# A change to a kernel

A Trainium2 kernel in raw Bass. Each change is traced through the code before it is run; then its result is given, and at the end why.

## The inputs

From the reference program:

~~~python
D_MODEL = 1024
BATCH = 1
SEQ = 256
DEPTH = 2
N_MEM = 256
HEAD_DIM = 64
N_MEM_HEADS = 4
MEM_WIDTH = N_MEM_HEADS * HEAD_DIM
CONV_WIDTH = D_MODEL - MEM_WIDTH
CONV_K = 3
N_Q_HEADS = CONV_WIDTH // HEAD_DIM
N_KV_HEADS = 4
GROUP = N_Q_HEADS // N_KV_HEADS
Q_WIDTH = N_Q_HEADS * HEAD_DIM
KV_WIDTH = N_KV_HEADS * HEAD_DIM
A_PROJ = 3 * CONV_WIDTH + MEM_WIDTH
B_PROJ = Q_WIDTH + MEM_WIDTH
WINDOW = 128
BLOCK = 128
REL_BUCKETS = 32
REL_MAX_DIST = 128
D_FF = ((8 * D_MODEL + 3 * 256 - 1) // (3 * 256)) * 256
N_A = DEPTH // 2
N_B = DEPTH - N_A
EPS = 1e-5
N_MIXERS = 2
N_ML_LAYERS = (DEPTH + 1) // 2
N_NSA_LAYERS = DEPTH // 2
RMS_EPS = 1e-6
LN_EPS = 1e-6
NEG_INF = -1e30
ML_INNER = 2 * D_MODEL
ML_HEADS = 4
ML_DH = ML_INNER // ML_HEADS
ML_CONV = 4
ML_QKV_BLK = 4
ML_NBLK = ML_INNER // ML_QKV_BLK
ML_CHUNK = 64
NSA_HEADS = 16
NSA_GROUPS = 4
NSA_HPG = NSA_HEADS // NSA_GROUPS
NSA_DK = 64
NSA_DV = 64
NSA_INNER = NSA_HEADS * NSA_DV
ROPE_DIM = NSA_DK // 4
def setup_inputs(seed=0):
    out = dict(first_inputs(seed))
    for name, value in second_inputs(seed + 1).items():
        if name != "x":
            out[name + "_2"] = value
    return out
def setup_inputs(seed=0):
    import zlib
    import numpy as np
    out = dict(_drawn_inputs(seed))
    spreads = {}
    factors = {'kv_norm': 3.934,
     'b_sinks': 6.75,
     'mem_norm': 7.967,
     'ml_conv_b_2': 3.077,
     'ml_ln_w_2': 5.395,
     'ml_skip_2': 8.0,
     'nsa_norm_2': 8.0,
     'nsa_b_gate_2': 8.0,
     'nsa_cmp_pe_2': 4.659,
     'final_norm_2': 2.957}
    for name, (base, spread) in spreads.items():
        noise = np.random.default_rng([zlib.crc32(name.encode()), seed]).standard_normal(out[name].shape)
        drawn = base * np.exp(spread * noise) if base else spread * noise
        out[name] = __import__('jax').numpy.asarray(drawn.astype(out[name].dtype))
    for name, factor in factors.items():
        out[name] = (out[name] * factor).astype(out[name].dtype)
    return out
~~~

## The kernel

This version passes the check below. Parts that the changes do not touch are left out, as marked.

~~~python
from contextlib import ExitStack
import numpy as np
import concourse.bass as bass
from concourse import mybir
F32 = mybir.dt.float32
F32R = mybir.dt.float32r
ALU = mybir.AluOpType
ACT = mybir.ActivationFunctionType
AX_X = mybir.AxisListType.X
P = 128
T = 256
D = 1024
KC = D // P
HD = 64
CONV_CH = 6
DFF = 2816
FC = DFF // P
# ... lines 18 to 21 left out
ML_HEADS = 4
ML_CH = 16
# ... lines 24 to 70 left out
FG = FC // 2
# ... lines 72 to 84 left out
Z_EARLY = (ML_CH - 2, ML_CH - 1)
Z_LATE = ML_CH - 2
def _ml_bank(e):
# ... lines 88 to 90 left out
    return ({Z_EARLY[0]: 3, Z_EARLY[1]: 7, Z_LATE - 2: 0, Z_LATE - 1: 5}.get(c)
            if c >= Z_LATE - 2 else 5 + c if c < 2 else 4 if c == 3 else (5, 3)[c % 2])
PM = _plan([("x", c) for c in range(3)] + [("z", c) for c in Z_EARLY] + [("x", c) for c in range(3, ML_CH)]
           + [("z", c) for c in range(Z_LATE)], _ml_bank)
PM_OUT = _plan([("out", c) for c in range(ML_CH)], [])
# ... lines 96 to 107 left out
Y_ML = Y_FFN1 + FG
Y_N = Y_ML + ML_CH
Y_OF_PAIR = [Y_A_SLOTS.index(6), Y_A_SLOTS.index(7)] + [Y_B + i for i in range(8)] + [Y_N + i for i in range(8)]
S_FFN0, S_FFN1, S_ML = 0, FC, 2 * FC
M_ML = CONV_CH
M_N = M_ML + ML_CH
# ... lines 114 to 126 left out
def build(nc, xT, x_d, memT, stream, cols_d, ident_d, causal_d, bias_d, swamask_d, rope_d, perm_d, sel_d, bd_d, mlw_d,
          gsel_d, gatew_d, w1_d, w2_d, rows_d, out):
    with ExitStack() as ctx:
# ... lines 130 to 139 left out
        def place(name, at, shape, dt=F32):
            return nc.alloc_sbuf_tensor_at(name, shape, dt, offset=base + at)
# ... lines 142 to 148 left out
        hxa_at = region(16384)
        hxa = place("hxa", hxa_at, [P, KC, 2, T], F32R)
# ... lines 151 to 190 left out
        F = region(12 * 384 * 4)
# ... lines 192 to 213 left out
        biasm = place("biasm", F, [P, 12, 384])
        swamask = place("swamask", Dr + 4096, [P, 384])
        grow1 = place("grow1", C + 12288, [P, D])
        xg = place("xg", C, [P, 2, D])
        mlw = place("mlw", C, [P, 2112])
        bdc = mlw[:, 0:192].rearrange("p (m r) -> p m r", r=4)
        wkr = mlw[:, 192:448].rearrange("p (c s r) -> p c s r", s=4, r=4)
        wifr = mlw[:, 448:1984].rearrange("p (m j r) -> p m j r", j=8, r=4)
        blkmask = mlw[:, 1984:2112].rearrange("p (b s) -> p b s", s=4)
        m4 = place("m4", C + 8448, [P, ML_CH, 4])
        g8 = place("g8", C + 8704, [P, 3 * ML_CH, 8])
        mbd = place("mbd", A + 8192, [P, ML_CH, P])
        bdv = place("bdv", F, [P, ML_CH, P])
        xpad = place("xpad", F + 8192, [P, 4, T + 3])
        gsel = place("gsel", F + 12352, [64, 36])
        cacc = place("cacc", C + 16384, [P, T])
        xconv = place("xconv", B, [P, ML_CH, T])
        mq = place("mq", C, [P, ML_CH, T])
        skipx = place("skipx", Dr, [P, ML_CH, T])
        mvt = place("mvt", E, [P, 2, ML_CH * P])
        g_f = place("g_f", A, [4, T])
        g_i = place("g_i", A + 1024, [4, T])
        g_n = place("g_n", A + 2048, [4, T])
        g_e = place("g_e", A + 3072, [4, T])
        g_F = place("g_F", A + 4096, [4, T])
        g_g = place("g_g", A + 5120, [4, T])
        g_M = place("g_M", A + 6144, [4, T])
        g_em = place("g_em", A + 7168, [4, T])
        h_s = place("h_s", A + 8192, [P, 2, 384])
        h_em = place("h_em", A + 8192 + 3072, [P, 2, T])
        h_r = place("h_r", A + 8192 + 5120, [P, T])
        h_a = place("h_a", A + 8192 + 6144, [P, T])
        h_t = place("h_t", A + 8192 + 7168, [P, T])
        h_sq = place("h_sq", F, [P, 4, T])
        h_w = place("h_w", F + 4096, [P, 2, 512])
        zlo = place("zlo", xsq_at, [P, 8, T])
# ... lines 250 to 257 stand in the diff
        nq = place("nq", Dr, [P, 8, T])
        nqr = place("nqr", Dr + 8192, [P, 8, T])
        ks = place("ks", E, [P, 2, T])
        kw = place("kw", E + 2048, [P, 2, T])
        vs = place("vs", E + 4096, [P, 2, T])
        vw = place("vw", E + 6144, [P, 2, T])
        kraw = place("kraw", E + 8192, [P, 2, T])
        vraw = place("vraw", C + 9216, [P, 2, T])
        glog = place("glog", E + 12800, [48, T])
        rt = place("rt", E + 10240, [P, T])
        h1 = place("h1", E + 11264, [P, 2, 4 * NCMP])
        n_y = place("n_y", E + 11776, [P, T])
        n_e = place("n_e", E + 12800, [P, 2, T])
        kcmp = place("kcmp", E + 14848, [P, 2, NCMP])
        vx = place("vx", E + 8192, [P, 2, 2, 2, HD])
        cs = place("cs", E + 14976, [P, 2, 4, NCMP])
        csum = place("csum", E + 15456, [P, 2, 4])
        ccoef = place("ccoef", E + 15488, [P, 2, 4])
        nprob = place("nprob", C, [P, 3, 768])
        npT = place("npT", C + 9216, [P, 2, 1024])
        pc = place("pc", xsq_at, [P, 2, P])
        ps = ctx.enter_context(nc.psum_tensor("ps", [P, 8, 512], F32))
        def col(name, i=0, n=1, rows=slice(0, P)):
            if name == "final1*ml":
                return gain2[:, i:i + 1]
            a = COLS[name][0] + i
            return cols[rows, a:a + n]
        landed = [sem(f"landed{i}") for i in range(RAW)]
        xT_landed = [sem(f"xT_landed{i}") for i in range(4)]
        x_landed, grow1_landed, grow2_landed = sem("x_landed"), sem("grow1_landed"), sem("grow2_landed")
        mem_landed, cols_landed, ident_landed, consts_landed, bias_landed, bd_landed, mlw_landed, w1_landed = (
            sem(n) for n in ("mem_landed", "cols_landed", "ident_landed", "consts_landed", "bias_landed", "bd_landed",
                             "mlw_landed", "w1_landed"))
        wh_ready, wl_ready, unit_done, proj_taken = (
            sem(n) for n in ("wh_ready", "wl_ready", "unit_done", "proj_taken"))
# ... lines 293 to 303 left out
        silu_ready, prod_ready, yhi_ready, y_ready, acc_done = (
            sem(n) for n in ("silu_ready", "prod_ready", "yhi_ready", "y_ready", "acc_done"))
# ... lines 306 to 309 left out
        conv_ready, xconv_ready, qk_ready, qk_copied, v_done, vmean_ready, skip_ready, mbd_ready, gw8_ready, gw8_zeroed = (
            sem(n) for n in ("conv_ready", "xconv_ready", "qk_ready", "qk_copied", "v_done", "vmean_ready",
                             "skip_ready", "mbd_ready", "gw8_ready", "gw8_zeroed"))
# ... lines 313 to 320 left out
        ml_summed, ml_den_ready, ml_squared, ml_sq_summed, ml_var_ready, ml_std_ready, ml_normed, ml_done = (
            sem(n) for n in ("ml_summed", "ml_den_ready", "ml_squared", "ml_sq_summed", "ml_var_ready",
                             "ml_std_ready", "ml_normed", "ml_done"))
# ... lines 324 to 333 left out
        def z_of(c):
            if c < 2:
                return zpre[:, c, :]
            return zlo[:, c, :] if c < 8 else zhi[:, c - 8, :]
# ... lines 338 to 379 left out
        def _(pe):
# ... lines 381 to 386 left out
            def project_to(u, s, bank, free, hx, first=None):
                if free is not None:
                    pe.wait_ge(proj_taken, free)
# ... lines 390 to 398 left out
            def project_tokens(c, hx):
                if c.free:
                    pe.wait_ge(proj_taken, c.free)
# ... lines 402 to 480 left out
            def out_unit(k, out_plan, y0, slots, b, plan):
                if k == 0:
                    pe.wait_ge(exp_ready, b)
                    pe.wait_ge(proj_taken, max(c.n for c in plan.values()) + 1)
                pe.wait_ge(y_ready, y0 + k + 1)
# ... lines 486 to 492 left out
            def scores(t):
# ... lines 494 to 496 left out
                pe.wait_ge(proj_taken, NEEDS[kind, layer, c])
# ... lines 498 to 526 left out
            def values(t):
                kind, layer, c = PAIRS[t]
                pe.wait_ge(pT_copied, t + 1)
                if t >= 1:
                    pe.wait_ge(y_ready, Y_OF_PAIR[t - 1] + 1)
                if kind == "mem" and layer == 0:
                    pe.wait_ge(proj_taken, PA["V", 0].n + 1)
# ... lines 534 to 546 left out
            def ffn(plan, f, rnd, y0, hs):
# ... lines 548 to 575 left out
                def group(g, i=None):
# ... lines 577 to 584 left out
                    pe.wait_ge(y_ready, at(y0 + g + 1, 2))
# ... lines 586 to 641 left out
            for c in range(ML_CH + 3):
                if c < ML_CH:
                    project(PM["x", c], hxa, 48 if c == 0 else None)
                elif c < ML_CH + 2:
                    project(PM["z", c - ML_CH], hxa)
                if c == 2:
                    project(PM["z", Z_EARLY[0]], hxa)
                    rrow(ROW_ML, 0)
                    project(PM["z", Z_EARLY[1]], hxa)
                    pe.wait_ge(bd_landed, 16)
                    pe.wait_ge(mbd_ready, 1)
                    pe.wait_ge(gw8_ready, 1)
                    pe.wait_ge(proj_taken, PM["z", Z_EARLY[1]].n + 1)
                if c >= 3:
                    chunk(c - 3)
            def ml_scores(h):
                pe.wait_ge(qk_copied, 4 * h + 4)
                if h >= 2:
                    pe.wait_ge(ml_weighed, h - 1)
                for c in range(4):
                    pe.matmul(ps[:, h % 2, 0:T], xconv[:, 4 * h + c, 0:P], mq[:, 4 * h + c, :], start=(c == 0),
                              stop=(c == 3))
                for c in range(4):
                    mm = pe.matmul(ps[:, h % 2, T:T + P], xconv[:, 4 * h + c, P:T], mq[:, 4 * h + c, P:T],
                                   start=(c == 0), stop=(c == 3))
                mm.then_inc(ml_scored, 1)
            def ml_rows(h):
                if h >= 1:
                    pe.wait_ge(ml_rows_copied, h)
                pe.matmul(ps[:, 2, 0:T], sel4[:, h, :], g_M[:], start=True, stop=True)
                pe.matmul(ps[:, 2, T:2 * T], sel4[:, h, :], g_em[:], start=True, stop=True).then_inc(ml_rows_made, 1)
            pe.wait_ge(qk_copied, ML_CH)
            ml_scores(0)
            pe.wait_ge(gq_copied, 1)
            pe.wait_ge(gsel_landed, 16)
            pe.matmul(ps[0:36, 3, 0:T], gsel[:], gq[:], start=True, stop=True).then_inc(gsum_ready, 1)
            ml_scores(1)
            project(PM["z", 2], hxa)
            pe.wait_ge(g_ready, 1)
            for st in range(2):
                mm = pe.transpose(ps[:, 3, T + 4 * st:T + 4 * st + 4], g_g[0:4, st * P:st * P + P], ident[0:4, 0:4])
            mm.then_inc(g_turned, 1)
            project(PM["z", 3], hxa)
            pe.wait_ge(v_centred, ML_HEADS)
            pe.wait_ge(g_em_ready, 1)
            pe.wait_ge(gcol_ready, 1)
            def ml_values(h):
# ... lines 689 to 695 stand in the diff
                for c in range(4):
                    o = 6 + c // 2
                    a = c % 2 * T
                    v = slice((4 * h + c) * P, (4 * h + c) * P + P)
                    pe.matmul(ps[:, o, a:a + T], mvt[:, 0, v], s[:, 0:T], start=True, stop=False)
                    mm = pe.matmul(ps[:, o, a + P:a + T], mvt[:, 1, v], s[:, T:T + P], start=False, stop=True)
                mm.then_inc(ml_summed, 1)
            def ml_var(h):
                pe.wait_ge(ml_den_ready, h + 1)
                pe.wait_ge(ml_squared, h + 1)
                for c in range(4):
                    mm = pe.matmul(ps[:, 4, T:2 * T], ones[:], h_sq[:, c, :], start=(c == 0), stop=(c == 3))
                mm.then_inc(ml_sq_summed, 1)
            def gate_chunks(a, b):
                for c in range(a, b):
                    if c == Z_LATE - 2:
                        pe.wait_ge(ml_weighed, 3)
                    project(PM["z", c], hxa)
            def ml_out(a, b):
                for c in range(a, b):
                    pe.wait_ge(y_ready, Y_ML + c + 1)
                    u = PM_OUT["out", c]
                    accumulate(u, u, c % 4, c == 0, c == ML_CH - 1)
            ml_rows(0)
            for h in range(ML_HEADS):
                if 0 < h < ML_HEADS - 1:
                    ml_scores(h + 1)
                if h + 1 < ML_HEADS:
                    ml_rows(h + 1)
                gate_chunks(*Z_BEFORE[h])
                ml_values(h)
                gate_chunks(*Z_BEHIND[h])
                if h == ML_HEADS - 1:
                    pe.wait_ge(proj_taken, PM["z", Z_LATE - 1].n + 1)
                    ml_out(0, 1)
                ml_var(h)
            ml_out(1, ML_CH)
            def rope_turn(r, bank, at):
                e = (("ks", 0), ("ks", 1), ("kw", 0), ("kw", 1))[r] if r < 4 else ("q", r - 4)
                pe.wait_ge(proj_taken, PN[e].n + 1)
# ... lines 736 to 764 left out
            for j, e in enumerate(N_PRE):
# ... lines 766 to 779 left out
                if j == 8:
                    pe.wait_ge(gw_ready, 1)
                    pe.wait_ge(proj_taken, PN["kw", 1].n + 1)
# ... lines 783 to 798 left out
            def n_scores(p):
                kc = p // 4
                pe.wait_ge(proj_taken, NEEDS["nsa", p])
# ... lines 802 to 836 left out
            def n_values(p):
# ... lines 838 to 841 left out
                else:
                    pe.wait_ge(prod_ready, M_N + p)
# ... lines 844 to 859 left out
            def n_output(a, b):
                for k in range(a, b):
                    if k == 0:
                        pe.wait_ge(n_exp, 2 * N_PAIRS)
                        pe.wait_ge(proj_taken, PN["z", 7].n + 1)
                    pe.wait_ge(y_ready, Y_N + k + 1)
                    accumulate(PN_OUT["out", k], PN_OUT["out", k], k, k == 0, k == KC - 1,
                               BY_TOKEN if k == KC - 1 else BY_HALF)
            for p in range(N_PAIRS):
                if p < N_PAIRS - 1:
                    if p >= 1:
                        pe.wait_ge(proj_taken, PN[N_FILL[p - 1][-1]].n + 1)
# ... lines 872 to 892 left out
        def _(act):
# ... lines 894 to 899 left out
            def ahead(u):
                if u + AHEAD < UNITS:
                    split(u + AHEAD)
# ... lines 903 to 938 left out
            def attend(a, b, plan, fills, out_plan):
                n = b - a
                done = 0
                for i in range(max(n + 3, len(fills) + 1)):
                    f = fills[i] if i < len(fills) else []
                    cs = [e for e in fills[i - 1] if e[0] == "c"] if 1 <= i <= len(fills) else []
                    if cs:
                        for e in f[:1]:
                            ahead_of(plan[e], e)
                        for e in cs:
                            high(t_y[:], e[1], e[1])
# ... lines 950 to 993 left out
            def high(src, slot, m):
                act.wait_ge(prod_ready, m + 1)
                act.activation(y[:, slot, 0, :], src, ACT.Copy).then_inc(yhi_ready, 1)
            def ffn(plan, f, q, s0, y0, rnd, gain):
# ... lines 998 to 1006 left out
                def group(g, i=None):
# ... lines 1008 to 1011 left out
                    for t in range(2):
# ... lines 1013 to 1016 left out
                        act.activation(f_s[:, t, :], ps[:, bank + t, 0:T], ACT.Silu, scale=rt2[:, q, t:t + 1])\
                            .then_inc(silu_ready, 1)
# ... lines 1019 to 1056 left out
            for j, e in enumerate(A_PRE):
# ... lines 1058 to 1062 left out
                if j and A_PRE[j - 1][0] == "c":
                    high(t_y[:], A_PRE[j - 1][1], A_PRE[j - 1][1])
# ... lines 1065 to 1090 left out
            for c in range(ML_CH + 3):
                if c < ML_CH:
                    if c == 0:
# ... lines 1094 to 1101 left out
                        for k in range(3):
                            ahead(PM["x", k].u)
                        ahead(PM["z", Z_EARLY[0]].u)
                    elif c == 1:
                        ahead(PM["z", Z_EARLY[1]].u)
# ... lines 1107 to 1111 left out
                    elif c >= 3:
                        ahead(PM["x", c].u)
                elif c < ML_CH + 2:
                    ahead(PM["z", c - ML_CH].u)
                if 1 <= c <= ML_CH:
                    act.wait_ge(conv_ready, c)
                    act.activation(xconv[:, c - 1, :], cacc[:], ACT.Silu, bias=col("mlconvb", c - 1))\
                        .then_inc(xconv_ready, 1)
                if c >= 3:
                    b = c - 3
                    act.wait_ge(qk_ready, b + 1)
                    act.activation(mq[:, b, :], ps[:, b % 2, 0:T], ACT.Copy).then_inc(qk_copied, 1)
                    if b % 4 == 3:
                        act.wait_ge(v_done, b + 1)
                        for st in range(2):
                            act.activation(mvt[:, st, 512 * (b // 4):512 * (b // 4) + 512], ps[:, (2, 7)[st], :],
                                           ACT.Copy, scale=-1.0 / 512, accum_out=vmean[:, st:st + 1])\
                                .then_inc(vmean_ready, 1)
                    act.activation(skipx[:, b, :], xconv[:, b, :], ACT.Copy, scale=col("skip", b))\
                        .then_inc(skip_ready, 1)
            for c in range(2):
                act.wait_ge(proj_taken, PM["z", c].n + 1)
                act.activation(z_of(c), z_of(c), ACT.Silu).then_inc(silu_ready, 1)
            act.wait_ge(v_done, ML_CH)
            act.activation(gq[:], ps[0:64, 3, 0:T], ACT.Copy).then_inc(gq_copied, 1)
            act.wait_ge(g_negabs, 1)
            link(act.activation(g_e[:], g_n[:], ACT.Exp))
            act.activation(g_e[:], g_e[:], ACT.Ln, bias=eps[0:4, 2:3]).then_inc(g_ln, 1)
            act.wait_ge(g_m, 1)
            act.activation(g_em[:], g_n[:], ACT.Exp, scale=-1.0).then_inc(g_em_ready, 1)
            ahead(PM["z", 2].u)
            ahead(PM["z", 3].u)
            def decays(h):
                act.wait_ge(ml_log_decayed, h + 1)
                act.activation(h_em[:, h % 2, :], ps[:, 2, T:2 * T], ACT.Copy).then_inc(ml_rows_copied, 1)
                act.activation(h_w[:, h % 2, 0:384], h_w[:, h % 2, 0:384], ACT.Exp).then_inc(ml_decayed, 1)
# ... lines 1148 to 1183 stand in the diff
            root2(Q_NSA, 1)
            for j, e in enumerate(N_PRE):
                ahead_of(PN[e], e)
                if j == 9:
                    act.wait_ge(h1_sum, 1)
                    act.activation(h1[:, 0, :], ps[:, 1, 0:4 * NCMP], ACT.Silu).then_inc(h1_ready, 1)
                    act.wait_ge(glog_done, 1)
                    act.activation(glog[:], ps[0:48, 4, T:2 * T], ACT.Copy).then_inc(glog_copied, 1)
                if j == 11:
                    act.wait_ge(h1_sum, 2)
                    act.activation(h1[:, 1, :], ps[:, 2, 0:4 * NCMP], ACT.Silu).then_inc(h1_ready, 1)
                    act.wait_ge(glog_ready, 1)
                    act.activation(gates[:], gates[:], ACT.Exp, scale=-1.0).then_inc(gexp_ready, 1)
            def n_exps(t):
                act.wait_ge(n_max, t + 1)
                if t >= 3:
                    act.wait_ge(n_turned, t - 2)
                for st in range(2):
                    o = slice(st * P, st * P + P + st * P)
                    for b in range(2):
                        e = act.activation(nprob[:, t % 3, 384 * b + o.start:384 * b + o.stop],
                                           ps[:, 2 * (t % 2) + b, o], ACT.Exp,
                                           bias=nmax[:, t % 2, 2 * b + st:2 * b + st + 1],
                                           accum_out=sums[:, t % 3, 2 * b + st:2 * b + st + 1])
                e.then_inc(n_exp, 1)
            def n_window(t):
                act.wait_ge(n_coef, t + 1)
                for st in range(2):
                    pr = nprob[:, t % 3, 384 + st * P:512 + 2 * st * P]
                    e = act.activation(pr, pr, ACT.Copy, scale=coef[:, t % 3, 2 + st:3 + st])
                e.then_inc(n_win, 1)
            def n_copy(t):
                act.wait_ge(n_turned, t + 1)
                if t >= 2:
                    act.wait_ge(n_out, t // 2)
                if t % 2 == 0:
# ... lines 1220 to 1225 left out
            def n_high(c):
                act.wait_ge(prod_ready, M_N + c + 1)
                act.activation(y[:, c, 0, :], n_y[:], ACT.Copy).then_inc(yhi_ready, 1)
            for p in range(N_PAIRS):
# ... lines 1230 to 1245 left out
                for e in N_FILL[p]:
                    if e[0] == "z":
                        act.wait_ge(proj_taken, PN[e].n + 1)
# ... lines 1249 to 1264 left out
        def _(dve):
# ... lines 1266 to 1270 left out
            def ahead(u):
                if u + AHEAD < UNITS:
                    low(u + AHEAD, u + AHEAD + 1)
# ... lines 1274 to 1302 left out
            def take_from(u, bank, dst, r, scale=None):
                dve.wait_ge(unit_done, u + 1)
                src = ps[:, bank, 0:T]
                if scale is None:
                    dve.tensor_tensor(dst, src, r[:], ALU.mult).then_inc(proj_taken, 1)
                else:
                    dve.scalar_tensor_tensor(out=dst, in0=src, scalar=scale, in1=r[:], op0=ALU.mult,
                                             op1=ALU.mult).then_inc(proj_taken, 1)
# ... lines 1311 to 1316 left out
            def take_tokens(c, dst, r):
# ... lines 1318 to 1321 left out
                mm.then_inc(proj_taken, 1)
# ... lines 1323 to 1325 left out
            def residual(rnd, u_last, order=BY_HALF):
                for p, (t, half) in enumerate(order):
# ... lines 1328 to 1332 left out
                    dve.tensor_tensor(x[:, t, o], x[:, t, o], ps[:, 2 * t + half, :], ALU.add).then_inc(x_ready, 1)
            def low_part(src, slot, yi):
                dve.wait_ge(yhi_ready, yi + 1)
                dve.tensor_tensor(y[:, slot, 1, :], src, y[:, slot, 0, :].bitcast(F32), ALU.subtract)\
                    .then_inc(y_ready, 1)
# ... lines 1338 to 1360 left out
            def maxima(t):
# ... lines 1362 to 1373 left out
                link(dve.tensor_tensor(sa, sa, biasm[:, h0:h0 + 4:3, :], ALU.add))
# ... lines 1375 to 1378 left out
            def probs(t):
                b = t % 2
                dve.wait_ge(exp_ready, t + 1)
                if PAIRS[t][0] == "swa":
                    link(dve.tensor_tensor(sums[:, b, 0:4], sums[:, b, 0:4], esink[:, b, :], ALU.add))
# ... lines 1384 to 1390 left out
            def pair_low(t):
                kind, layer, c = PAIRS[t]
                low_part(ps[:, 6, 0:T], c + (6 if kind == "mem" else 0), Y_OF_PAIR[t])
            def ffn(plan, f, q, s0, y0, rnd, u_last, gain, stage, between, later=None):
# ... lines 1395 to 1398 left out
                def group(g, i=None):
# ... lines 1400 to 1403 left out
                    for t in range(2):
                        dve.wait_ge(silu_ready, at(s0 + 2 * g + t + 1, 4))
# ... lines 1406 to 1414 left out
                    dve.tensor_tensor(y[:, sl, 1, :], ps[:, bank, :].rearrange("p (c t) -> p c t", c=2),
                                      y[:, sl, 0, :].bitcast(F32), ALU.subtract).then_inc(y_ready, 1)
# ... lines 1417 to 1446 left out
            def take_a(e):
# ... lines 1448 to 1459 left out
                dve.wait_ge(proj_taken, c.n + 1)
                link(dve.tensor_tensor(cu[:, 2:T + 2], t_u[:], t_c[:], ALU.mult))
                link(dve.tensor_scalar(t_y[:], cu[:, 0:T], col("aconv", j), None, ALU.mult))
                for tap in (1, 2):
                    link(dve.scalar_tensor_tensor(out=t_y[:], in0=cu[:, tap:tap + T],
                                                  scalar=col("aconv", 6 * tap + j), in1=t_y[:], op0=ALU.mult,
                                                  op1=ALU.add))
                dve.tensor_tensor(t_y[:], t_y[:], t_b[:], ALU.mult).then_inc(prod_ready, 1)
                low_part(t_y[:], j, Y_A_SLOTS.index(j))
# ... lines 1469 to 1518 left out
            def score_weights():
                dve.wait_ge(mlw_landed, 16)
                link(dve.tensor_tensor(wkr, wkr, bdc[:, 0:ML_CH, :].unsqueeze(2).to_broadcast([P, ML_CH, 4, 4]), ALU.mult))
                link(dve.tensor_reduce(m4[:], wkr, AX_X, ALU.add))
# ... lines 1523 to 1525 left out
            def gate_sum_weights():
                link(dve.tensor_tensor(wifr, wifr, bdc.unsqueeze(2).to_broadcast([P, 3 * ML_CH, 8, 4]), ALU.mult))
                link(dve.tensor_reduce(g8[:], wifr, AX_X, ALU.add))
                dve.wait_ge(gw8_zeroed, 1)
                dve.tensor_tensor(gw8[:, 0, :, 0:8], g8[:, 0:ML_CH, :], g8[:, ML_CH:2 * ML_CH, :], ALU.add)
# ... lines 1531 to 1540 left out
            def centre(h):
                for st in range(2):
                    dve.wait_ge(vmean_ready, 2 * h + st + 1)
                    v = mvt[:, st, 512 * h:512 * h + 512]
                    e = dve.tensor_scalar(v, ps[:, (2, 7)[st], :], vmean[:, st:st + 1], None, ALU.add)
# ... lines 1546 to 1548 left out
            for c in range(ML_CH + 4):
                if c < ML_CH:
                    xp = xpad[:, c % 4, :]
                    ch = PM["x", c]
                    if c == 0:
# ... lines 1554 to 1560 left out
                        for k in range(3):
                            ahead(PM["x", k].u)
                        rows(ROW_ML, 0, Rm)
                        for k in range(3):
                            take_from(PM["x", k].u, PM["x", k].bank, xpad[:, k, 3:T + 3], Rm)
                        for z in Z_EARLY:
                            take(PM["z", z], z_of(z), Rm)
# ... lines 1568 to 1572 left out
                    dve.wait_ge(proj_taken, ch.n + 1)
# ... lines 1574 to 1576 left out
                    for tap in (1, 2, 3):
                        e = dve.scalar_tensor_tensor(out=cacc[:], in0=xp[:, tap:tap + T],
                                                     scalar=col("mlconv", ML_CH * tap + c), in1=cacc[:],
                                                     op0=ALU.mult, op1=ALU.add)
# ... lines 1581 to 1583 left out
                    if c < 2:
                        ahead(PM["z", Z_EARLY[c]].u)
                if c >= 3 and (c - 3) % 4 == 3:
                    centre((c - 3) // 4)
                if ML_CH <= c < ML_CH + 2:
                    ahead(PM["z", c - ML_CH].u)
                if ML_CH < c <= ML_CH + 2:
                    take(PM["z", c - ML_CH - 1], z_of(c - ML_CH - 1), Rm)
            dve.wait_ge(gsum_ready, 1)
            dve.tensor_scalar(g_i[:], ps[0:4, 3, 0:T], col("bif", rows=slice(0, 4)), None, ALU.add)
            link(dve.tensor_scalar(g_f[:], ps[32:36, 3, 0:T], col("bif", rows=slice(32, 36)), None, ALU.add))
            link(dve.tensor_scalar(g_n[:], g_f[:], -1.0, None, ALU.mult))
            dve.tensor_tensor(g_n[:], g_n[:], g_f[:], ALU.min).then_inc(g_negabs, 1)
            dve.wait_ge(g_ln, 1)
            link(dve.tensor_scalar(g_n[:], g_f[:], 0.0, None, ALU.min))
            link(dve.memset(g_f[:], 1.0))
            link(dve.tensor_tensor(g_n[:], g_n[:], g_e[:], ALU.subtract))
            link(dve.tensor_tensor_scan(g_F[:], g_f[:], g_n[:], 0.0, ALU.mult, ALU.add))
            dve.tensor_tensor(g_g[:], g_i[:], g_F[:], ALU.subtract).then_inc(g_ready, 1)
            dve.wait_ge(g_ready, 1)
            link(dve.tensor_tensor_scan(g_M[:], g_g[:], g_g[:], 0.0, ALU.max, ALU.max))
            link(dve.tensor_tensor(g_n[:], g_F[:], g_M[:], ALU.add))
            dve.tensor_scalar(g_M[:], g_M[:], -1.0, None, ALU.mult).then_inc(g_m, 1)
            dve.wait_ge(g_turned, 1)
            dve.tensor_copy(gcol[:], ps[:, 3, T:T + 8].rearrange("p (s h) -> p s h", s=2)).then_inc(gcol_ready, 1)
            dve.wait_ge(gcol_ready, 1)
            def decays(h):
                dve.wait_ge(ml_rows_made, h + 1)
                w = h_w[:, h % 2, :]
                dve.tensor_scalar(w[:, 0:T], ps[:, 2, 0:T], gcol[:, 0, h:h + 1], 0.0, ALU.add, ALU.min)
                dve.tensor_scalar(w[:, T:T + P], ps[:, 2, P:T], gcol[:, 1, h:h + 1], 0.0, ALU.add, ALU.min)\
                    .then_inc(ml_log_decayed, 1)
            def weigh(h):
                dve.wait_ge(ml_masked, h + 1)
                dve.wait_ge(ml_scored, h + 1)
                dve.scalar_tensor_tensor(out=h_s[:, h % 2, :], in0=ps[:, h % 2, 0:384], scalar=ML_SCALE,
                                         in1=h_w[:, h % 2, 0:384], op0=ALU.mult, op1=ALU.mult).then_inc(ml_weighed, 1)
            def gate_chunks(a, b):
# ... lines 1622 to 1642 stand in the diff
            for h in range(ML_HEADS):
# ... lines 1644 to 1651 stand in the diff
                dve.wait_ge(ml_summed, h + 1)
                link(dve.tensor_tensor(h_a[:], ps[:, 4, 0:T], h_em[:, h % 2, :], ALU.max))
                e = dve.scalar_tensor_tensor(out=h_a[:], in0=ps[:, 4, 0:T], scalar=-1.0, in1=h_a[:],
                                             op0=ALU.mult, op1=ALU.max)
                e.then_inc(ml_den_ready, 1)
                dve.wait_ge(ml_den_ready, h + 1)
# ... lines 1658 to 1689 stand in the diff
            ahead(PM_OUT["out", ML_CH - 1])
            def rotate(r, bank, at):
                src = (ks[:, 0, :], ks[:, 1, :], kw[:, 0, :], kw[:, 1, :])[r] if r < 4 else nq[:, r - 4, :]
                dst = src if r < 4 else nqr[:, r - 4, :]
                dve.wait_ge(q_turned, r + 1)
                dve.tensor_tensor(rt[:], ps[:, bank, at:at + T], rope[:, 1, :], ALU.mult)
                link(dve.tensor_tensor(dst, src, rope[:, 0, :], ALU.mult))
                dve.tensor_tensor(dst, dst, rt[:], ALU.add).then_inc(q_roped, 1)
                dve.wait_ge(q_roped, r + 1)
            for j, e in enumerate(N_PRE):
                c = PN[e]
                if j == 0:
                    ahead(c.u)
                    invert2(Q_NSA)
                    diagonal(rt2[:, Q_NSA, :])
                    ahead(c.u + 1)
                    rows(ROW_NSA, 4, R)
                    take_from(c.u, c.bank, kraw[:, 0, :], R)
                elif j > 1:
                    ahead_of(c, e)
                if e[0] in ("vs", "vw"):
                    take_tokens(c, vs if e[0] == "vs" else vw, rt2[:, Q_NSA, :])
                elif e[0] == "q":
                    take(c, nq[:, e[1], :], R, scale=SCALE)
                elif j:
                    take(c, {"kc": kraw, "vc": vraw, "ks": ks, "kw": kw}[e[0]][:, e[1], :], R)
                if 5 <= j <= 8:
                    rotate(j - 5, 3 * ((j - 5) % 2), 0)
                if j == 9:
                    rotate(4, 0, 0)
                    dve.wait_ge(glog_turned, 1)
                    for st in range(2):
                        b = dve.scalar_tensor_tensor(out=gates[:, st, :], in0=ps[:, 4, 64 + 48 * st:112 + 48 * st],
                                                     scalar=rt2[:, Q_NSA, st:st + 1], in1=col("bgate", 0, 48),
                                                     op0=ALU.mult, op1=ALU.add)
# ... lines 1725 to 1730 left out
            link(dve.tensor_scalar(gates[:], gates[:], 1.0, None, ALU.add))
# ... lines 1732 to 1745 left out
            def n_maxima(t):
# ... lines 1747 to 1749 left out
                dve.tensor_tensor(diag, diag, causal[:].unsqueeze(1).unsqueeze(1).to_broadcast([P, 2, 2, P]), ALU.add)                    .then_inc(dve_chain, 1)
# ... lines 1751 to 1753 left out
                link(dve.tensor_tensor(cs[:, t // 2 % 2, 2 * (t % 2):2 * (t % 2) + 2, :].rearrange("p s n -> p (s n)"),
                                       ps[:, 2 * (t % 2), 384:384 + 2 * NCMP], col("cmpmask", 0, 2 * NCMP), ALU.add))
# ... lines 1756 to 1763 left out
            def n_cmp_probs(p):
# ... lines 1765 to 1767 left out
                link(dve.tensor_reduce(csum[:, p % 2, :], c4, AX_X, ALU.add))
# ... lines 1769 to 1793 left out
            def n_gate(c):
                dve.wait_ge(z_tanh, c + 1)
                dve.scalar_tensor_tensor(out=zs[:, c, :], in0=n_e[:, c % 2, :], scalar=1.0, in1=zs[:, c, :], op0=ALU.add,
# ... lines 1797 to 1799 left out
                if c >= 1:
                    dve.wait_ge(y_ready, Y_N + c)
                dve.scalar_tensor_tensor(out=n_y[:], in0=ps[:, 6, 0:T], scalar=0.5, in1=zs[:, c, :], op0=ALU.mult,
                                         op1=ALU.mult).then_inc(prod_ready, 1)
            for p in range(N_PAIRS):
# ... lines 1805 to 1831 left out
                if p >= 2:
                    low_part(n_y[:], p - 2, Y_N + p - 2)
            n_gate(N_PAIRS - 2)
            low_part(n_y[:], N_PAIRS - 2, Y_N + N_PAIRS - 2)
# ... lines 1836 to 1838 left out
            low_part(n_y[:], N_PAIRS - 1, Y_N + N_PAIRS - 1)
# ... lines 1840 to 1853 left out
        def _(pool):
            def sum_squares(n):
                for p in range(1, 4):
                    pool.wait_ge(sq_ready, 4 * n + p + 1)
                    q = xsq
                    if p > 1:
                        pool.wait_ge(sq_added, 2 * n + p - 1)
                    e = nc.gpsimd.tensor_tensor(q[:, 0:2, :], q[:, 0:2, :], q[:, 2 * p:2 * p + 2, :], ALU.add)
                    e.then_inc(sq_added if p < 3 else sq_summed, 1)
            sum_squares(0)
            pool.wait_ge(unit_done, PF0["gu", 0, 0])
            for dst, src in ((causal[:], causal_d), (rope[:], rope_d), (perm[:], perm_d), (sel4[:], sel_d),
                             (w2[:], w2_d), (gatew[:], gatew_d)):
                pool.dma_start(dst, src).then_inc(consts_landed, 16)
            pool.wait_ge(lo_ready, 8)
            pool.dma_start(swamask[:], swamask_d).then_inc(swamask_landed, 16)
            pool.wait_ge(swamask_landed, 16)
            for h in range(12):
                pool.wait_ge(unit_done, PF0["gu", 0, 0] + 8 + 4 * h)
                pool.dma_start(biasm[:, h, :], bias_d[:, h, :]).then_inc(bias_landed, 16)
                pool.wait_ge(bias_landed, 16 * (h + 1))
                nc.gpsimd.tensor_tensor(biasm[:, h, :], biasm[:, h, :], swamask[:], ALU.add).then_inc(bias_ready, 1)
            pool.wait_ge(x_ready, 12)
            pool.dma_start(grow1[:], rows_d[0]).then_inc(grow1_landed, 16)
            pool.dma_start(mlw[:], mlw_d).then_inc(mlw_landed, 16)
            pool.dma_start(bdv[:], bd_d).then_inc(bd_landed, 16)
            nc.gpsimd.memset(gw8[:], 0.0).then_inc(gw8_zeroed, 1)
            pool.wait_ge(ssq_ready, 2 * Q_ML + 2)
            pool.dma_start(gsel[:], gsel_d).then_inc(gsel_landed, 16)
            def skip(h):
                pool.wait_ge(skip_ready, ML_CH)
                pool.wait_ge(ml_normed, h + 1)
                xc = skipx[:, 4 * h:4 * h + 4, :]
                nc.gpsimd.tensor_tensor(xc, xc, h_sq[:], ALU.add).then_inc(ml_done, 1)
            for h in range(ML_HEADS):
                pool.wait_ge(ml_decayed, h + 1)
# ... lines 1890 to 1896 stand in the diff
            pool.wait_ge(x_ready, 20)
            pool.dma_start(grow2[:], rows_d[1]).then_inc(grow2_landed, 16)
            def blocks(kv, kc):
                view = (kraw, vraw)[kv][:, kc, :].rearrange("p (b a q) -> p a b q", a=8, q=2)
                for par in range(2):
                    rows = slice(HD * par, HD * par + HD)
                    pos = col("pe", 32 * kv, 32, rows).rearrange("p (a q) -> p a q", q=2)
                    for q in range(2):
                        for th in range(2):
                            e = nc.gpsimd.tensor_tensor(
                                blk[HD * q:HD * q + HD, kv, 8 * th:8 * th + 8, 2 * kc + par, :],
                                view[rows, :, th:th + NCMP, q],
                                pos[:, 8 * th:8 * th + 8, q].unsqueeze(2).to_broadcast([HD, 8, NCMP]), ALU.add)
                return e
            for j in range(4):
                pool.wait_ge(proj_taken, PN[N_PRE[j]].n + 1)
                blocks(j // 2, j % 2).then_inc(blk_ready, 1)
            pool.wait_ge(ssq_ready, 2 * Q_NSA + 2)
            pool.wait_ge(blk_ready, 4)
            nc.gpsimd.memset(vx[:], 0.0)
            nc.gpsimd.memset(pc[:], 0.0).then_inc(n_zeroed, 1)
            for c in range(1, N_PAIRS):
                pool.wait_ge(proj_taken, PN["q", c].n + 1)
                nc.gpsimd.tensor_tensor(nqr[:, c, :], nq[:, c, :], rope[:, 0, :], ALU.mult).then_inc(q_cos, 1)
                pool.wait_ge(q_cos, c)
                pool.wait_ge(rt_ready, c)
                nc.gpsimd.tensor_tensor(nqr[:, c, :], nqr[:, c, :], rt[:], ALU.add).then_inc(q_roped, 1)
def stream_units(a):
    units = []
    def chunk(w, lo_or_cols):
        cols = np.arange(lo_or_cols, lo_or_cols + P) if np.isscalar(lo_or_cols) else lo_or_cols
        units.append(w[:, cols].reshape(KC, P, P).transpose(1, 0, 2).reshape(P, 1024))
    def tokens(w, lo):
        v = w[:, lo:lo + 256].reshape(2, 4, P, 256).transpose(0, 2, 1, 3).reshape(2, P, 1024)
        units.extend([v[0], v[1]])
# ... lines 1932 to 1969 left out
    for kind, c in PM:
# ... lines 1971 to 2084 left out
~~~

## The check

Each version is built for the chip and then run in the instruction-level simulator with its race detector on. The run must end, and the outputs must be finite and agree with the reference within bounds. A version can fail by a data race, a semaphore race, a deadlock, NaN or inf, wrong values, a read of memory that it has not written, or a refusal by the build. The simulator fills memory that was never written with NaN and refuses most reads of bytes that still belong to an earlier tile.

## Change 1, to the kernel above

~~~diff
--- before.py
+++ after.py
@@ -250,8 +250,6 @@
         zhi = place("zhi", F + 8192, [P, 8, T])
         zpre = place("zpre", F + 16384, [P, 2, T])
         gq = place("gq", A, [64, T])
-        z_s = place("z_s", hxa_at, [P, 2, T])
-        z_y = place("z_y", hxa_at + 2048, [P, 2, T])
         w1 = place("w1", B, [P, 2, 16, P])
         blk = place("blk", F, [P, 2, 16, 4, NCMP])
         zs = place("zs", F + 8192, [P, 8, T])
@@ -689,7 +687,7 @@
                 pe.wait_ge(ml_weighed, h + 1)
                 pe.wait_ge(v_centred, h + 1)
                 if h >= 1:
-                    pe.wait_ge(ml_done, h)
+                    pe.wait_ge(ml_normed, h)
                 s = h_s[:, h % 2, :]
                 pe.matmul(ps[:, 4, 0:T], ones[:], s[:, 0:T], start=True, stop=False)
                 pe.matmul(ps[:, 4, P:T], ones[:], s[:, T:T + P], start=False, stop=True)
@@ -1148,36 +1146,42 @@
             def gate_chunks(a, b):
                 for c in range(a, b):
                     ahead(PM["z", c].u)
-            def gate_silu(c):
-                act.wait_ge(proj_taken, PM["z", Z_LATE - 1].n + 1)
-                if c >= 2:
-                    act.wait_ge(prod_ready, M_ML + c - 1)
-                act.activation(z_s[:, c % 2, :], z_of(c), ACT.Silu).then_inc(silu_ready, 1)
-            def gated(a, b):
+            def gate_silu(a, b):
                 for c in range(a, b):
-                    high(z_y[:, c % 2, :], c % 4, M_ML + c)
-                    if 2 <= c + 1 < ML_CH:
-                        gate_silu(c + 1)
-                    ahead(PM_OUT["out", c])
+                    act.wait_ge(proj_taken, PM["z", c].n + 1)
+                    act.activation(z_of(c), z_of(c), ACT.Silu).then_inc(silu_ready, 1)
+            def gate_high(c):
+                high(z_of(c), c % 4, M_ML + c)
             decays(0)
             for h in range(ML_HEADS):
                 if h + 1 < ML_HEADS:
                     decays(h + 1)
                 gate_chunks(*Z_BEFORE[h])
-                if h == ML_HEADS - 1:
-                    gated(0, 2)
+                if h == 1:
+                    for c in range(2):
+                        gate_high(c)
                 act.wait_ge(ml_summed, h + 1)
                 if h >= 1:
-                    act.wait_ge(ml_sq_summed, h)
+                    act.wait_ge(ml_done, h)
                 for b in range(2):
                     e = act.activation(h_sq[:, 2 * b:2 * b + 2, :], ps[:, 6 + b, :], ACT.Square)
                 e.then_inc(ml_squared, 1)
                 gate_chunks(*Z_BEHIND[h])
                 if h == ML_HEADS - 1:
-                    gated(2, 6)
+                    for c in range(6):
+                        if c < 2:
+                            gate_silu(2 + 2 * c, 4 + 2 * c)
+                        else:
+                            gate_high(c)
+                            gate_silu(3 * c, min(3 * c + 3, ML_CH))
+                        if c < 5:
+                            ahead(PM_OUT["out", c])
                 act.wait_ge(ml_var_ready, h + 1)
                 act.activation(h_t[:], h_t[:], ACT.Sqrt, bias=eps[:, 1:2]).then_inc(ml_std_ready, 1)
-            gated(6, ML_CH)
+            ahead(PM_OUT["out", 5])
+            for c in range(6, ML_CH):
+                gate_high(c)
+                ahead(PM_OUT["out", c])
             root_table()
             highs(hxa, "nsa", 4, TURNED)
             square_sums(Q_NSA, 4)
@@ -1622,21 +1626,25 @@
                 for c in range(a, b):
                     ahead(PM["z", c].u)
                     take(PM["z", c], z_of(c), Rm)
+            def gate(c):
+                dve.wait_ge(silu_ready, S_ML + c + 1)
+                if c % 4 == 0:
+                    dve.wait_ge(ml_done, c // 4 + 1)
+                dve.tensor_tensor(z_of(c), z_of(c), skipx[:, c, :], ALU.mult).then_inc(prod_ready, 1)
+            def gate_low(c):
+                low_part(z_of(c), c % 4, Y_ML + c)
             def gated(a, b):
                 for c in range(a, b):
                     if c < ML_CH:
-                        dve.wait_ge(silu_ready, S_ML + c + 1)
-                        if c >= 2:
-                            dve.wait_ge(y_ready, Y_ML + c - 1)
-                        if c % 4 == 0:
-                            dve.wait_ge(ml_done, c // 4 + 1)
-                        dve.tensor_tensor(z_y[:, c % 2, :], z_of(c) if c < 2 else z_s[:, c % 2, :], skipx[:, c, :],
-                                          ALU.mult)\
-                            .then_inc(prod_ready, 1)
-                    if c >= 1:
-                        low_part(z_y[:, (c - 1) % 2, :], (c - 1) % 4, Y_ML + c - 1)
-                        if c < ML_CH:
-                            ahead(PM_OUT["out", c - 1])
+                        gate(c)
+                    gate_low(c - 1)
+                    if c < ML_CH:
+                        ahead(PM_OUT["out", c - 1])
+            def add_skip(h):
+                dve.wait_ge(ml_normed, h + 1)
+                dve.wait_ge(skip_ready, ML_CH)
+                xc = skipx[:, 4 * h:4 * h + 4, :]
+                dve.tensor_tensor(xc, xc, h_sq[:], ALU.add).then_inc(ml_done, 1)
             gate_chunks(2, 4)
             decays(0)
             weigh(0)
@@ -1644,8 +1652,12 @@
                 if h + 1 < ML_HEADS:
                     decays(h + 1)
                 gate_chunks(*Z_BEFORE[h])
-                if h == ML_HEADS - 1:
-                    gated(0, 2)
+                if h == 1:
+                    gate(0)
+                    gate(1)
+                if h == 2:
+                    gate_low(0)
+                    gate_low(1)
                 if h + 1 < ML_HEADS:
                     weigh(h + 1)
                 dve.wait_ge(ml_rows_copied, h + 1)
@@ -1658,32 +1670,40 @@
                 link(dve.reciprocal(h_r[:], h_a[:]))
                 gate_chunks(*Z_BEHIND[h])
                 if h == ML_HEADS - 1:
-                    gated(2, 4)
+                    gate(2)
+                    ahead(PM_OUT["out", 0])
+                    gate(3)
+                    gate_low(2)
+                    ahead(PM_OUT["out", 1])
                 dve.wait_ge(ml_sq_summed, h + 1)
                 link(dve.scalar_tensor_tensor(out=h_t[:], in0=ps[:, 4, T:2 * T], scalar=1.0 / 512, in1=h_r[:],
                                               op0=ALU.mult, op1=ALU.mult))
                 dve.tensor_tensor(h_t[:], h_t[:], h_r[:], ALU.mult).then_inc(ml_var_ready, 1)
                 if h == ML_HEADS - 1:
-                    gated(4, 7)
+                    gate(4)
+                    gate_low(3)
+                    ahead(PM_OUT["out", 2])
+                    gate(5)
+                    gate_low(4)
+                    ahead(PM_OUT["out", 3])
+                    gated(6, 7)
                 dve.wait_ge(ml_std_ready, h + 1)
                 link(dve.reciprocal(h_a[:], h_t[:]))
                 if h == ML_HEADS - 1:
-                    gated(7, 8)
+                    gated(7, 9)
                 link(dve.tensor_tensor(h_a[:], h_a[:], h_r[:], ALU.mult))
                 for c in range(4):
                     if h == ML_HEADS - 1 and c == 2:
-                        gated(8, 9)
+                        gated(9, 11)
                     e = dve.scalar_tensor_tensor(out=h_sq[:, c, :], in0=ps[:, 6 + c // 2, c % 2 * T:c % 2 * T + T],
                                                  scalar=col("lnw", 4 * h + c), in1=h_a[:], op0=ALU.mult,
                                                  op1=ALU.mult)
                 e.then_inc(ml_normed, 1)
-                if h == ML_HEADS - 1:
-                    gated(9, 10)
-                    dve.wait_ge(ml_normed, h + 1)
-                    dve.wait_ge(skip_ready, ML_CH)
-                    xc = skipx[:, 4 * h:4 * h + 4, :]
-                    dve.tensor_tensor(xc, xc, h_sq[:], ALU.add).then_inc(ml_done, 1)
-            gated(10, ML_CH + 1)
+                if h == 2:
+                    add_skip(h)
+            gated(11, 12)
+            add_skip(ML_HEADS - 1)
+            gated(12, ML_CH + 1)
             dve.wait_ge(x1_ready, 2)
             residual(4, PM_OUT["out", ML_CH - 1])
             lows_turned(hxa, "nsa", 7, TURNED)
@@ -1890,7 +1910,7 @@
                 d = h_w[:, h % 2, :].rearrange("p (i c) -> p i c", c=T)[:, :, 0:P]
                 nc.gpsimd.affine_select(out=d, in_=d, compare_op=ALU.is_ge, fill=0.0, base=0,
                                         pattern=[[0, 2], [1, P]], channel_multiplier=-1).then_inc(ml_masked, 1)
-                if h >= 1:
+                if 1 <= h < ML_HEADS - 1:
                     skip(h - 1)
             pool.wait_ge(prod_ready, M_N)
             pool.dma_start(w1[:], w1_d).then_inc(w1_landed, 16)
~~~

### Trace

1. Hunks in order.
- Placement: `z_s`, `z_y` (inside hxa) are removed.
- PE `ml_values`: wait `ml_done >= h` becomes `ml_normed >= h`; guards PSUM banks 4, 6, 7.
- ACT: `gate_silu(a, b)` works in place on `z_of(c)`; `gate_high(c)` reads `z_of(c)`; highs 0 and 1 move to h = 1; the `h_sq` square waits `ml_done` instead of `ml_sq_summed`; `ahead(PM_OUT ...)` calls are laid out anew.
- DVE helpers: `gate`, `gate_low`, `gated`, `add_skip`; the `y_ready` wait goes.
- DVE loop: gates 0 and 1 at h = 1, lows 0 and 1 at h = 2, a hand-unrolled part at h = 3 with explicit `ahead` calls, skip 2 on DVE.
- Pool: `skip` only for heads 0 and 1.

2. Removed names. `z_s` and `z_y` have no use left in the printed new code. Their bytes go back to hxa alone, so nothing new lands there.

3. PE `ml_values(h)` with the weaker wait. Can it overwrite bank 6 or 7 too early? The readers of head h-1 are the ACT squares and the four DVE `h_sq` products. `e.then_inc(ml_normed, 1)` is on the last product, and DVE reached it through `ml_sq_summed`, which PE gave after `ml_squared`. Bank 4's 0:T was read before `ml_den_ready`, and T:2T before `ml_var_ready`. `pe.wait_ge(ml_normed, h)` covers all of these.

4. `h_sq` reuse. The skip add still reads `h_sq` of head h-1 when PE makes head h. ACT now has `act.wait_ge(ml_done, h)` before the squares. For h = 1, 2 Pool's skip(0), skip(1) supply 1 and 2; for h = 3 DVE's `add_skip(2)` supplies 3. The removed `ml_sq_summed` wait is implied, since `ml_normed` comes after it. Closed.

5. Two engines increment `ml_done`. Could `add_skip(2)` satisfy ACT's wait for 2? It runs after DVE saw `ml_sq_summed >= 3`, which needs `ml_squared >= 3`, which ACT gives only after `ml_done >= 2`. So the first two increments are Pool's, and the last two are DVE's in queue order, with a chain through head 3 between them. No semaphore race.

6. Does h = 1 hang? DVE `gate(0)` waits `ml_done >= 1`. Pool iteration 1 needs `ml_decayed >= 2`, from ACT `decays(1)` at ACT's h = 0, fed by DVE `decays(1)` at DVE's h = 0. Pool then needs `ml_normed >= 1`, already given. ACT highs 0 and 1 wait for `prod_ready` from those gates, and the silus of z 0 and 1 were done before the loop. At h = 2 DVE lows 0 and 1 wait for highs that ACT issued at h = 1. No cycle.

7. In-place z. For c = 2 the order is take (`proj_taken`), ACT silu, DVE gate (`silu_ready >= S_ML + 3`), ACT high (`prod_ready`), DVE low (`yhi_ready`). ACT silus are (2,4), (4,6), (6,9), (9,12), (12,15), (15,16): exactly 14 after the two early ones. Each z has its own bytes, so the dropped `y_ready` double-buffer wait has nothing left to protect. z 14 and 15 were taken early and wait on their own smaller n. Closed by the per-chunk waits.

8. y slots. high(4) rewrites slot 0, which PE reads for output 0. ACT calls ahead 0 to 3 before it, the same set as before the change. DVE's low(4) comes after `yhi_ready` of high(4), so it inherits ACT's order. The slot waits inside `split` are left out, but the ACT sequence relative to highs is unchanged: ahead(5) and high(6) keep their order too.

9. ACT weight preparation. The loop gives ahead 0, 1, 2, 3, 4 (`if c < 5`), then 5 explicitly, then 6 to 15. Sixteen calls, none missing.

10. DVE weight preparation, counted the same way. Old code: `gated` called `ahead(PM_OUT["out", c - 1])` for c = 1 to 15, which is 0 to 14, then the unchanged `ahead(PM_OUT["out", ML_CH - 1])` gave 15. New code at h = 3:
- gate(2), ahead 0;
- gate(3), low(2), ahead 1;
- gate(4), low(3), ahead 2;
- gate(5), low(4), ahead 3;
- `gated(6, 7)`: gate(6), low(5), `ahead(PM_OUT["out", 5])`.

Then `gated(7, 9)` gives 6, 7; (9, 11) gives 8, 9; (11, 12) gives 10; (12, 17) gives 11 to 14; 15 after. The set is 0 to 3 and 5 to 15. Is ahead 4 elsewhere? The h = 1 and h = 2 additions call `gate`, `gate_low` and `add_skip` only, and those bodies hold no `ahead`. It is missing.

11. What the missing call does. DVE's `ahead(u)` is `if u + AHEAD < UNITS: low(u + AHEAD, u + AHEAD + 1)`: one unit per call, so the next call does not catch up. Unit U = PM_OUT["out", 4] + AHEAD never gets its low part. That unit exists, because output 4 of this layer has eleven more outputs and the whole NSA layer after it. The bodies of `low` and of PE's weight wait are left out; the semaphore `wl_ready` is declared for this handshake beside `wh_ready`. With a count of units made, low(U+1) brings the count to U+1, so PE would start U on the old low contents of its slot, and every later unit would be released by its successor's low.

12. Does it then end? Each later unit v waits for count v+1, now reached with low(v+1), which is called AHEAD units early, so the stream can limp on. The last unit UNITS-1 has no successor: the count stops at UNITS-1 and PE waits for UNITS. The last output's `accumulate` does not finish, so the final residual and output store wait for ever. The stale low part of U alone would be a finite error, but the run does not reach an output comparison.

13. Remaining places. `add_skip` operands are SBUF fp32 on DVE, legal. `gate(8)` needs `ml_done >= 3`, given at h = 2; `gate(12)` needs 4, given by `add_skip(3)` just before `gated(12, ...)`. Pool's w1 load waits `prod_ready >= M_N`, still all sixteen products. PE `ml_out(0, 1)` needs `y_ready` for low(0), now earlier, and still follows the `proj_taken` wait for z 13. `ml_weighed >= 4` puts bank 2's last row reads before it.

14. Weighing. The buffer, bank and `ml_done` reordering holds on every printed line. The certain fault, on every schedule, is DVE's skipped `ahead(PM_OUT["out", 4])`: one weight unit has no low part and the ready count stays one short. The forecast is a hang with PE waiting for the last weight count; wrong values from the stale low part are the second candidate if the unseen wait is not a plain count.

Verdict before the run: it deadlocks (chance of passing: 4 in 100).

### Result

The version deadlocked.

~~~text
DeadlockException: Deadlock detected!
simulate(): machine quiescent with 39 timeline(s) still parked — deadlock:
  core 0 I-248: parked on SemWait { wait: SyncWait { sync_type: semaphore, id: 142, ant_name: Some("out_ready"), wait_mode: sem_ge_imm, wait_value: Some(1), wait_reg: None }, receive_overhead_ns: 0 }
  core 0 I-5498: parked on SemWait { wait: SyncWait { sync_type: semaphore, id: 119, ant_name: Some("wl_ready"), wait_mode: sem_ge_imm, wait_value: Some(272), wait_reg: None }, receive_overhead_ns: 29 }
  core 0 I-7019: parked on SemWait { wait: SyncWait { sync_type: semaphore, id: 126, ant_name: Some("x_ready"), wait_mode: sem_ge_imm, wait_value: Some(22), wait_reg: None }, receive_overhead_ns: 8 }
[cut]
~~~

## Trying a fix

Steps 10 to 12 found this. `wl_ready` >= 272 fits PE's wait for the last unit, one low part short; the parked `x_ready` >= 22 and `out_ready` >= 1 likely follow from it. The printed list is cut. DVE must call `ahead(PM_OUT["out", 4])` between calls 3 and 5.

~~~diff
--- before.py
+++ after.py
@@ -1687,4 +1687,5 @@
                     gate_low(4)
                     ahead(PM_OUT["out", 3])
+                    ahead(PM_OUT["out", 4])
                     gated(6, 7)
                 dve.wait_ge(ml_std_ready, h + 1)
~~~

DVE then calls 0 to 15 once each, in order, so every unit gets its own low part and the last count is reached. ACT issues its call 4 before it waits for `ml_var_ready`, which DVE has given by then, and `gate(4)` and `gate_low(4)` precede the new call, so no cycle shows. The remaining risk is a race or wrong value that the deadlock hid, such as in the left-out slot waits; the printed orders speak against it. Chance of passing: 90 in 100.

The patched version passed the check.

The pass confirms that the single missing DVE call was the fault; the patched version was not run on a chip. This is a cure: the new line names output 4 once, in order, and gives up no part of the change. That the parked `wl_ready` wait belongs to PE, and that the two other waits follow from it, rests on left-out lines. ACT's calls need no mending, as they already name all sixteen outputs.

## Why change 1 failed

The rule is read from the printed `ahead` and from the parked wait, since the body of `low` is left out: each unit needs one low part and, it appears, one increment of `wl_ready`. Before the change, the single loop in `gated` named every output but the last. The Trainium skill's page on debugging hangs lists unsatisfiable semaphore waits as a cause of hangs, so a chip would hang as well (not run).

The trace in hindsight. The forecast of the trace was right, and step 10 decided it by listing the calls. Steps 11 and 12 rested on the left-out bodies of `low` and of PE's weight wait. The parked wait supports the plain count and settles the doubt left in step 14; that 272 equals `UNITS` is likely, as the constant is not printed. The stale low part, named as second candidate, is gone from the patched version because `ahead(PM_OUT["out", 4])` there prepares unit `PM_OUT["out", 4] + AHEAD`. One sentence of step 8 is too broad: the ACT order relative to the highs is not wholly unchanged, because high(1) now runs at h = 1, before ahead(0), where the old code called ahead(0) first. The patched version keeps that early high(1) and passes, so it is not the fault.

To carry over. When a loop that prepares one unit per call is unrolled or its index offset is changed, list the exact units each engine prepares across every call site, and compare the list with the full range, on each engine of the handshake.
